# A change to a kernel

A Trainium2 kernel in raw Bass. Each change is traced through the code before it is run; then its result is given, and at the end why.

## The inputs

From the reference program:

~~~python
D_MODEL = 1024
BATCH = 1
SEQ = 2048
DEPTH = 1
DEC_BATCH = 8
DEC_SEQ = 4
PAST_LEN = 16384
PAGE_SIZE = 128
MIX_W = D_MODEL
H_GLA = 4
DV_GLA = MIX_W // 2 // H_GLA
DK_GLA = DV_GLA // 2
GLA_RANK = 16
GLA_TAU = 16.0
H_GDN = 4
DK_GDN = MIX_W // 2 // H_GDN
DV_GDN = DK_GDN
GDN_CONV_W = 4
D_FF = ((8 * D_MODEL // 3) + 127) // 128 * 128
FFN_CONV_W = 3
CHUNK = 32
EPS = 1e-6
GLA_QK = H_GLA * DK_GLA
GLA_V = H_GLA * DV_GLA
GDN_QK = H_GDN * DK_GDN
GDN_V = H_GDN * DV_GDN
GDN_CONV_C = 2 * GDN_QK + GDN_V
IN_SIZES = [GLA_QK, GLA_QK, GLA_V, GLA_V, GLA_RANK, GDN_CONV_C, GDN_V, H_GDN, H_GDN]
N_IN = sum(IN_SIZES)
IN_IDX = list(np.cumsum(IN_SIZES)[:-1].tolist())
kernel_name = "hymba_gla_gdn_convffn_step"
_drawn_inputs = setup_inputs
def setup_inputs(seed: int = 0) -> dict:
    key = jax.random.key(seed)
    ks = jax.random.split(key, 24)
    nrm = jax.random.normal
    f32 = jnp.float32
    dt_min, dt_max = 0.001, 0.1
    dt0 = jnp.exp(jax.random.uniform(ks[13], (DEPTH, H_GDN), f32) * (np.log(dt_max) - np.log(dt_min)) + np.log(dt_min))
    return {
        "x_prompt": nrm(ks[0], (BATCH, SEQ, D_MODEL), f32),
        "x_sample": nrm(ks[1], (DEC_BATCH, DEC_SEQ, D_MODEL), f32),
        "state_gla": 0.3 * nrm(ks[2], (DEPTH, DEC_BATCH, H_GLA, DK_GLA, DV_GLA), f32),
        "state_gdn": 0.1 * nrm(ks[3], (DEPTH, DEC_BATCH, H_GDN, DK_GDN, DV_GDN), f32),
        "state_gdn_conv": nrm(ks[4], (DEPTH, DEC_BATCH, GDN_CONV_W - 1, GDN_CONV_C), f32),
        "state_ffn_conv": nrm(ks[5], (DEPTH, DEC_BATCH, FFN_CONV_W - 1, 2 * D_FF), f32),
        "norm1_g": 1.0 + 0.02 * nrm(ks[6], (DEPTH, D_MODEL), f32),
        "w_in": nrm(ks[7], (DEPTH, D_MODEL, N_IN), f32) * D_MODEL ** -0.5,
        "gla_w_a2": nrm(ks[8], (DEPTH, GLA_RANK, GLA_QK), f32) * GLA_RANK ** -0.5,
        "gla_b_a": 0.1 * nrm(ks[9], (DEPTH, GLA_QK), f32),
        "gla_norm_g": 1.0 + 0.02 * nrm(ks[10], (DEPTH, DV_GLA), f32),
        "gdn_conv_w": nrm(ks[11], (DEPTH, GDN_CONV_W, GDN_CONV_C), f32) * GDN_CONV_W ** -0.5,
        "gdn_a_log": jnp.log(jax.random.uniform(ks[12], (DEPTH, H_GDN), f32, 1.0, 16.0)),
        "gdn_dt_bias": dt0 + jnp.log(-jnp.expm1(-dt0)),
        "gdn_norm_g": 1.0 + 0.02 * nrm(ks[14], (DEPTH, DV_GDN), f32),
        "w_out": nrm(ks[15], (DEPTH, MIX_W, D_MODEL), f32) * MIX_W ** -0.5,
        "norm2_g": 1.0 + 0.02 * nrm(ks[16], (DEPTH, D_MODEL), f32),
        "w_up": nrm(ks[17], (DEPTH, D_MODEL, 2 * D_FF), f32) * D_MODEL ** -0.5,
        "ffn_conv_w": nrm(ks[18], (DEPTH, FFN_CONV_W, 2 * D_FF), f32) * FFN_CONV_W ** -0.5,
        "w_down": nrm(ks[19], (DEPTH, D_FF, D_MODEL), f32) * D_FF ** -0.5,
        "norm_f_g": 1.0 + 0.02 * nrm(ks[20], (D_MODEL,), f32),
    }
def setup_inputs(seed=0):
    import zlib
    import numpy as np
    out = dict(_drawn_inputs(seed))
    spreads = {}
    factors = {'gla_norm_g': 6.229, 'gdn_norm_g': 7.196, 'norm2_g': 2.864, 'norm_f_g': 2.95}
    for name, (base, spread) in spreads.items():
        noise = np.random.default_rng([zlib.crc32(name.encode()), seed]).standard_normal(out[name].shape)
        drawn = base * np.exp(spread * noise) if base else spread * noise
        out[name] = __import__('jax').numpy.asarray(drawn.astype(out[name].dtype))
    for name, factor in factors.items():
        out[name] = (out[name] * factor).astype(out[name].dtype)
    return out
~~~

## The kernel

This version passes the check below. Parts that the changes do not touch are left out, as marked.

~~~python
import math
from contextlib import ExitStack
import concourse.bass as bass
from concourse import mybir
F32 = mybir.dt.float32
I32 = mybir.dt.int32
ALU = mybir.AluOpType
ACT = mybir.ActivationFunctionType
AX_X = mybir.AxisListType.X
D = 1024
T = 2048
NB, TS = 8, 4
S = NB * TS
C = 128
TILES = T // C
KT = D // C
# ... lines 17 to 20 left out
CT = QKV // C
# ... lines 22 to 25 left out
O_QA, O_VA, O_GA, O_LOW, O_QKV, O_Z, O_BETA, O_DEC = 0, 512, 1024, 1536, 1552, 3088, 3600, 3604
# ... lines 27 to 34 left out
DFF = 2816
FT = DFF // C
ALL = T + S
UB = 5
UW = ALL // UB
YT = TILES + 1
def mixers(nc, x_prompt, x_sample, state_gla, state_gdn, state_conv, norm1_g, w_in, w_a2, b_a,
           gla_g, conv_w, a_log, dt_bias, gdn_g, mix_t,
           gla_p, gdn_p, conv_p, gla_s, gdn_s, conv_s):
    with ExitStack() as ctx:
        def sb(name, shape, dt=F32):
            return ctx.enter_context(nc.sbuf_tensor(name, shape, dt))
        bank = [ctx.enter_context(nc.psum_tensor(f"mixer_bank{i}", [C, 512], F32)) for i in range(8)]
        w = sb("w_in_sb", [C, KT, NIN])
        ident = sb("ident", [C, C])
# ... lines 50 to 91 left out
        cv = sb("cv", [C, CT, C])
        th = sb("th", [C, CT, C])
# ... lines 94 to 121 left out
        mq_gla = after_w(8192, 2 * NB * S, 2, NB, S)
        mq_gdn = after_w(8704, H * NB * S, H, NB, S)
# ... lines 124 to 131 stand in the diff
        s_x_loaded = sem("x_loaded")
        s_masks_made = sem("masks_made")
# ... lines 134 to 152 left out
        s_tap = sem("tap")
# ... lines 154 to 247 left out
        def _(sp):
# ... lines 249 to 256 left out
            for p in range(3):
                cols = slice(p * 512, p * 512 + 512)
# ... lines 259 to 310 left out
        def _(gp):
# ... lines 312 to 351 left out
            def mixer(t, n, sample):
# ... lines 353 to 372 left out
                half = (len(levels) + 1) // 2
# ... lines 374 to 672 left out
                def fill(i, j):
                    for part in range(i, j):
                        project(m, part, C)
# ... lines 676 to 830 left out
                def fill(g):
                    if g == 0:
                        act.wait_ge(s_turned, 5 * n)
                        act.wait_ge(s_va_copied, n)
                        act.wait_ge(s_d_rel, n)
                        act.wait_ge(s_gates_silu, 2 * n)
                        act.wait_ge(s_gates_tanh, 3 * n)
                    evacuate(m, g, C)
# ... lines 839 to 851 left out
        def _(dve):
# ... lines 853 to 863 left out
            def mixer(t, n, sample, front):
# ... lines 865 to 940 left out
                for tap in (2, 3):
                    if tap:
                        dve.wait_ge(s_tap, 4 * t + tap)
                    for c in range(CT):
                        if sample:
                            src = cx[:, c, 0:NB * 7].rearrange("p (b i) -> p b i", b=NB)[:, :, tap:tap + TS]
                            dst = cv[:, c, 0:S].rearrange("p (b i) -> p b i", b=NB)
                        else:
                            src, dst = cx[:, c, tap:tap + C], cv[:, c, :]
# ... lines 950 to 971 left out
                half = (len(levels) + 1) // 2
# ... lines 973 to 1076 left out
                for a in range(len(levels)):
                    last = a == len(levels) - 1
# ... lines 1079 to 1109 left out
                dve.tensor_reduce(o_ss[0:N, 1, :], osq[1][0:N, :, :], AX_X, ALU.add).then_inc(s_o_summed, 1)
# ... lines 1111 to 1121 left out
                if sample:
# ... lines 1123 to 1136 left out
                    for pos in range(8):
# ... lines 1138 to 1140 left out
                        dve.tensor_tensor(hs_gla[r, h, 4 * q:4 * q + 4, :], hs_gla[r, h, 4 * q:4 * q + 4, :],
                                          heads(3 + pos % 2)[r], ALU.add).then_inc(s_sg_new, 1)
                    for pos in range(8):
                        h, q = divmod(pos, 2)
                        dve.wait_ge(s_sd_done, TILES + pos + 1)
                        dve.tensor_tensor(hs_gdn[:, h, 4 * q:4 * q + 4, :], hs_gdn[:, h, 4 * q:4 * q + 4, :],
                                          heads(pos % 2), ALU.add).then_inc(s_sd_new, 1)
# ... lines 1148 to 1159 left out
            with dve.Fori(1, TILES - 1) as t:
                later = dve.snap(t + 3)
                mixer(t, dve.snap(t + 1), False, (lambda: front_norm(later, C), lambda: front_out(later, C)))
            mixer(TILES - 1, TILES, False, (lambda: None, lambda: None))
            dve.tensor_copy(cx[:, :, 0:NB * 7].rearrange("p c (b i) -> p c b i", b=NB)[:, :, :, 0:3],
# ... lines 1165 to 1171 stand in the diff
        bank = [ctx.enter_context(nc.psum_tensor(f"out_bank{i}", [C, 512], F32)) for i in range(8)]
        wo = sb("wo", [C, KT, D])
        g2 = sb("g2", [C, KT])
        mx = [sb(f"mx{i}", [C, KT, C]) for i in range(2)]
        yn = [sb(f"yn{i}", [C, D]) for i in range(2)]
# ... lines 1177 to 1180 left out
        def sem(name):
            return ctx.enter_context(nc.semaphore(name))
        s_wo_loaded = sem("wo_loaded")
        s_x_in = sem("x_in")
# ... lines 1185 to 1193 left out
        s_y_lned = sem("y_lned")
        s_y_rsed = sem("y_rsed")
# ... lines 1196 to 1201 stand in the diff
        def _(sp):
            sp.dma_start(mx[0][:, :, :], mix_t.rearrange("(k p) n -> p k n", p=C)[:, :, 0:C])\
                .then_inc(s_mx_loaded[0], 16)
            for k in range(KT):
                sp.dma_start(wo[:, k, :], w_out[k * C:(k + 1) * C, :]).then_inc(s_wo_loaded, 16)
            sp.wait_ge(s_made_eps, 1)
            sp.dma_start(y[:, 0:TILES, :], x_prompt.rearrange("(t p) d -> p t d", p=C)).then_inc(s_x_in, 16)
            sp.dma_start(y[0:S, TILES, :], x_sample).then_inc(s_x_in, 16)
            sp.dma_start(g2[:, :], norm2_g.rearrange("(k p) -> p k", p=C), allow_slow_non_contiguous=True).then_inc(s_x_in, 16)
            sp.dma_start(stage[0:3, :], ffn_w).then_inc(s_cw_staged, 16)
            sp.dma_start(stage[3:19, :], state_ffn).then_inc(s_cw_staged, 16)
            src = mix_t.rearrange("(k p) n -> p k n", p=C)
            sp.dma_start(mx[1][:, :, :], src[:, :, C:2 * C]).then_inc(s_mx_loaded[1], 16)
            with sp.Fori(0, TILES // 2 - 1) as i:
                n = sp.snap(2 * i)
                sp.wait_ge(s_out_done, n + 1)
                sp.dma_start(mx[0][:, :, :], src[:, :, bass.ds((n + 2) * C, C)]).then_inc(s_mx_loaded[0], 16)
                sp.wait_ge(s_out_done, n + 2)
# ... lines 1220 to 1227 stand in the diff
                             pattern=[[-1, C]], channel_multiplier=1).then_inc(s_made_ident, 1)
        @block.tensor
        def _(pe):
# ... lines 1231 to 1239 left out
            def turn(t, p):
                pe.wait_ge(s_y_normed, t + 1)
                if not isinstance(t, int) or t >= 2:
                    pe.wait_ge(s_hn_kept, t - 1)
# ... lines 1244 to 1253 left out
            pe.wait_ge(s_wo_loaded, 16 * KT)
# ... lines 1255 to 1268 left out
        def _(act):
            def norm(n):
# ... lines 1271 to 1278 left out
                act.activation(y_rs[:, :], y_ln[:, :], ACT.Exp, scale=-0.5).then_inc(s_y_rsed, 1)
# ... lines 1280 to 1289 left out
        def _(dve):
            def tile(t, p, N):
                dve.wait_ge(s_out_done, t + 1)
                yt = y[:, bass.ds(t, 1), :]
                for e in range(2):
                    v = yt[:, :, e * 512:e * 512 + 512].rearrange("p t d -> p (t d)")
                    dve.tensor_tensor(v, v, bank[2 * p + e][:, :], ALU.add).then_inc(s_y_new, 1)
# ... lines 1297 to 1301 left out
            def keep(t, p, N):
                dve.wait_ge(s_y_turned, t + 1)
                for b in range(2):
                    x = dve.tensor_tensor(hn[:, 4 * b:4 * b + 4, bass.ds(t * C, N)],
                                          bank[4 + 2 * p + b][:, :].rearrange("p (k i) -> p k i", k=4)[:, :, 0:N],
                                          g2[:, 4 * b:4 * b + 4].unsqueeze(2).to_broadcast([C, 4, N]), ALU.mult)
                x.then_inc(s_hn_kept, 1)
            dve.memset(eps[:, :], EPS)
            dve.memset(y[:, TILES, :], 0.0).then_inc(s_made_eps, 1)
            dve.wait_ge(s_x_in, 48)
# ... lines 1312 to 1315 left out
            keep(1, 1, C)
            with dve.Fori(1, TILES // 2) as i:
                n = dve.snap(2 * i)
                tile(n + 1, 1, C)
                keep(n, 0, C)
# ... lines 1321 to 1351 stand in the diff
        s_mtanh = sem("mtanh")
        s_msilu = sem("msilu")
# ... lines 1354 to 1359 stand in the diff
        s_f_sq = sem("f_sq")
        s_f_rsed = sem("f_rsed")
        s_f_out = sem("f_out")
        s_y_stored = sem("y_stored")
# ... lines 1364 to 1399 stand in the diff
                sp.dma_start(ffn_p[r].rearrange("(f c) -> f c", c=C), tailt[:, r, :])\
                    .then_inc(s_tails_stored, 16)
            sp.dma_start(ffn_s.rearrange("r (f c) -> f r c", c=C), tailt[:, 2:, :])\
                .then_inc(s_tails_stored, 16)
            with sp.Fori(0, TILES) as t:
# ... lines 1405 to 1407 left out
            sp.wait_ge(s_f_out, YT)
            sp.dma_start(y_s, y[0:S, TILES, :]).then_inc(s_y_stored, 16)
            sp.wait_ge(s_y_stored, 16 * YT)
# ... lines 1411 to 1472 stand in the diff
                         bank[r][0:2 * FT, :].rearrange("p (r c) -> p r c", c=C))
# ... lines 1474 to 1480 stand in the diff
                    act.wait_ge(s_f_sq, t - 1)
                act.activation(act_[t % 2][0:N, 0:D], y[0:N, t, :], ACT.Square, accum_out=f_ss[0:N, t:t + 1])\
                    .then_inc(s_f_sq, 1)
            act.wait_ge(s_f_sq, YT)
            act.activation(f_ln[:, :], f_ss[:, :], ACT.Ln, scale=1.0 / D, bias=eps[:, :]).then_inc(s_f_sq, 1)
            act.wait_ge(s_f_sq, YT + 1)
# ... lines 1487 to 1569 stand in the diff
                N = S if t == TILES else C
                dve.scalar_tensor_tensor(out=y[0:N, t, :], in0=y[0:N, t, :], scalar=f_rs[0:N, t:t + 1],
                                         in1=gf[0:N, :], op0=ALU.mult, op1=ALU.mult).then_inc(s_f_out, 1)
def hybrid_layer(nc, x_prompt, x_sample, state_gla, state_gdn, state_gdn_conv, state_ffn_conv,
                 norm1_g, w_in, gla_w_a2, gla_b_a, gla_norm_g, gdn_conv_w, gdn_a_log, gdn_dt_bias,
                 gdn_norm_g, w_out, norm2_g, w_up, ffn_conv_w, w_down, norm_f_g,
# ... lines 1576 to 1582 stand in the diff
           norm1_g[0], w_in[0], gla_w_a2[0], gla_b_a[0], gla_norm_g[0], gdn_conv_w[0],
           gdn_a_log[0], gdn_dt_bias[0], gdn_norm_g[0], mix_t,
           gla_p[0, 0],
# ... lines 1586 to 1599 stand in the diff
        "gdn_dt_bias", "gdn_norm_g", "w_out", "norm2_g", "w_up", "ffn_conv_w", "w_down", "norm_f_g"]
_OUTS = [(1, T, D), (NB, TS, D), (1, 1, H, DKA, DV), (1, 1, H, DV, DV), (1, 1, 3, QKV),
         (1, 1, 2, 2 * DFF), (1, NB, H, DKA, DV), (1, NB, H, DV, DV), (1, NB, 3, QKV),
         (1, NB, 2, 2 * DFF)]
def kernel(**inputs):
    import numpy as _np
# ... lines 1606 to 1612 stand in the diff
        arrays[f"in_{name}_dram"] = a
        args.append(nc.dram_tensor(f"in_{name}_dram", a.shape, _mybir.dt.from_np(a.dtype),
                                   kind="ExternalInput").ap())
    for i, shape in enumerate(_OUTS):
        args.append(nc.dram_tensor(f"out_{i}_dram", shape, F32, kind="ExternalOutput").ap())
# ... lines 1618 to 1620 left out
~~~

## The check

Each version is built for the chip and then run in the instruction-level simulator with its race detector on. The run must end, and the outputs must be finite and agree with the reference within bounds. A version can fail by a data race, a semaphore race, a deadlock, NaN or inf, wrong values, a read of memory that it has not written, or a refusal by the build. The simulator fills memory that was never written with NaN and refuses most reads of bytes that still belong to an earlier tile.

## Change 1, to the kernel above

~~~diff
--- before.py
+++ after.py
@@ -124,8 +124,10 @@
         mw_gdn = after_w(9728, H * NB * S, H, NB, S)
         mk_gla = after_w(10752, NB * 2 * C, NB, 2 * C)
         mk_gdn = after_w(12800, NB * H * DV, NB, H, DV)
+        taken = []
         def sem(name):
-            return ctx.enter_context(nc.semaphore(name))
+            taken.append(ctx.enter_context(nc.semaphore(name)))
+            return taken[-1]
         s_w_loaded = sem("w_loaded")
         s_consts_loaded = sem("consts_loaded")
         s_taps_loaded = sem("taps_loaded")
@@ -1165,7 +1167,8 @@
                             cw[:, :, 4:28].rearrange("p c (b i) -> p c b i", b=NB))\
                 .then_inc(s_halo_kept, 1)
             mixer(TILES, TILES + 1, True, (lambda: None, lambda: None))
-def out_projection(nc, x_prompt, x_sample, w_out, norm2_g, ffn_w, state_ffn, mix_t, y, hn, cwt, ident):
+    return range(taken[0].num, taken[-1].num + 1)
+def out_projection(nc, x_prompt, x_sample, w_out, norm2_g, ffn_w, state_ffn, mix_t, hn_t, y, hn, cwt, ident, spent):
     with ExitStack() as ctx:
         def sb(name, shape, dt=F32):
             return ctx.enter_context(nc.sbuf_tensor(name, shape, dt))
@@ -1196,6 +1199,7 @@
         s_y_normed = sem("y_normed")
         s_y_turned = sem("y_turned")
         s_hn_kept = sem("hn_kept")
+        s_hn_stored = sem("hn_stored")
         block = ctx.enter_context(nc.Block())
         PER = 22
         @block.sync
@@ -1220,8 +1224,17 @@
                 sp.dma_start(mx[1][:, :, :], src[:, :, bass.ds((n + 3) * C, C)]).then_inc(s_mx_loaded[1], 16)
             sp.wait_ge(s_out_done, TILES - 1)
             sp.dma_start(mx[0][:, :, 0:S], src[:, :, T:T + S]).then_inc(s_mx_loaded[0], 16)
+            dst = hn_t.rearrange("(k p) n -> p k n", p=C)
+            with sp.Fori(0, TILES // 4) as i:
+                sp.wait_ge(s_hn_kept, sp.snap(4 * i + 4))
+                cols = bass.ds(i * 4 * C, 4 * C)
+                sp.dma_start(dst[:, :, cols], hn[:, :, cols]).then_inc(s_hn_stored, 16)
+            sp.wait_ge(s_hn_kept, YT)
+            sp.dma_start(dst[:, :, T:T + S], hn[:, :, T:T + S]).then_inc(s_hn_stored, 16)
+            sp.wait_ge(s_hn_stored, 16 * (TILES // 4 + 1))
         @block.gpsimd
         def _(gp):
+            gp.sem_clear(spent)
             gp.memset(ident[:, :], 0.0).then_inc(s_made_ident, 1)
             gp.wait_ge(s_made_ident, 1)
             gp.affine_select(out=ident[:, :], in_=ident[:, :], compare_op=ALU.not_equal, fill=1.0, base=0,
@@ -1321,31 +1334,54 @@
                 tile(n + 2, 0, C)
                 keep(n + 1, 1, C)
             keep(TILES, 0, S)
-def mlp(nc, w_up, w_down, norm_f_g, y, hn, cwt, ident, y_p, y_s, ffn_p, ffn_s):
+def mlp(nc, w_up, w_down, norm_f_g, hn_t, y, cwt, ident, y_p, y_s, ffn_p, ffn_s):
     with ExitStack() as ctx:
         def sb(name, shape, dt=F32):
             return ctx.enter_context(nc.sbuf_tensor(name, shape, dt))
+        PASSES = ((0, 2, 256, 0, 8), (T // 2, 3, 176, 8, 9))
+        J0 = (0, 2 * FT)
+        Q0 = (0, 16 * FT)
+        PW = T // 2 + S
+        HK = KT // 2
+        B11, B21, B22, T1, T2, T3, T4 = range(7)
+        S1, S2, S3, S4 = range(4)
         bank = [ctx.enter_context(nc.psum_tensor(f"mlp_bank{i}", [C, 512], F32)) for i in range(8)]
+        run_bank, p_bank, q_bank = bank[0:2], bank[2], bank[3]
+        xb = sb("xb", [C, 7, HK, 528])
         wu = [sb(f"wu{i}", [C, 2, KT, C]) for i in range(2)]
-        wd = sb("wd", [C, D])
-        raw = [sb(f"raw{e}", [C, 2 + T]) for e in range(2)]
-        raws = [sb(f"raws{e}", [C, NB, 2 + TS]) for e in range(2)]
+        ws = [sb(f"ws{i}", [C, 4, HK, C]) for i in range(2)]
+        wd = [sb(f"wd{i}", [C, D]) for i in range(2)]
+        raw = [[sb(f"raw{i}{e}", [C, 2 + PW]) for e in range(2)] for i in range(2)]
+        raws = [[sb(f"raws{i}{e}", [C, NB, 2 + TS]) for e in range(2)] for i in range(2)]
+        halo = sb("halo", [C, 2, FT, 2])
         cf = [sb(f"cf{i}", [C, 2, 19]) for i in range(2)]
-        cv = [sb(f"mcv{e}", [C, UW]) for e in range(2)]
-        th = sb("mth", [C, UW])
-        act_ = [sb(f"act{i}", [C, ALL]) for i in range(2)]
+        cv = [sb(f"mcv{e}", [C, 512]) for e in range(2)]
+        th = sb("mth", [C, 512])
+        act_ = [sb(f"act{i}", [C, PW]) for i in range(2)]
         tails = sb("tails", [C, 2 + 2 * NB, 2 * FT])
-        tailt = sb("tailt", [2 * FT, 2 + 2 * NB, C])
+        tailt = xb[:, :, :, :].rearrange("p b k n -> p (b k n)")[0:2 * FT, 0:(2 + 2 * NB) * C]\
+            .rearrange("p (r c) -> p r c", c=C)
         gf = wu[0][:, 0, :, :].rearrange("p k c -> p (k c)")
         f_ss, f_ln, f_rs = (sb(x, [C, YT]) for x in ("f_ss", "f_ln", "f_rs"))
         eps = sb("eps_mlp", [C, 1])
         def sem(name):
             return ctx.enter_context(nc.semaphore(name))
+        s_x_in = [sem(f"x_in_group{g}") for g in range(3)]
+        s_xt_made = sem("xt_made")
+        s_xt_step = sem("xt_step")
         s_wu_loaded = [sem("wu_loaded0"), sem("wu_loaded1")]
-        s_wd_loaded = sem("wd_loaded")
+        s_ws_step = sem("ws_step")
+        s_ws_made = sem("ws_made")
+        s_wd_loaded = [sem("wd_loaded0"), sem("wd_loaded1")]
         s_gf_loaded = sem("gf_loaded")
-        s_up_done = sem("up_done")
-        s_up_out = sem("up_out")
+        s_m1, s_m2, s_m3, s_m4, s_m5, s_m6, s_m7 = (sem(f"product{i}") for i in range(1, 8))
+        s_m1_out = sem("m1_out")
+        s_u2_out = sem("u2_out")
+        s_u3_out = sem("u3_out")
+        s_c21_out = sem("c21_out")
+        s_p_added = sem("p_added")
+        s_q1_added = sem("q1_added")
+        s_q2_added = sem("q2_added")
         s_cf_made = sem("cf_made")
         s_zeros_made = sem("zeros_made")
         s_mtap = sem("mtap")
@@ -1354,6 +1390,7 @@
         s_act_made = sem("act_made")
         s_down_done = sem("down_done")
         s_y_added = sem("y_added")
+        s_raws_made = sem("raws_made")
         s_tails_kept = sem("tails_kept")
         s_tails_turned = sem("tails_turned")
         s_tails_out = sem("tails_out")
@@ -1364,36 +1401,60 @@
         s_tails_stored = sem("tails_stored")
         s_gp_held_mlp = sem("gp_held_mlp")
         block = ctx.enter_context(nc.Block())
-        NG = 2 * UB
-        ND = 2 * YT
-        LAST = UW - S
-        def schedule(engine, up, down):
-            up(0, 0)
-            up(1, 1)
-            down(0, 0)
-            with engine.Fori(1, FT // 2) as i:
-                f = engine.snap(2 * i)
-                up(f, 0)
-                down(f - 1, 1)
-                up(f + 1, 1)
-                down(f, 0)
-            down(FT - 1, 1)
-        def later(f, k=1):
-            return not isinstance(f, int) or f >= k
+        END_J = 5 * FT
+        END_Q = 2 * YT * FT
+        def group(ps, f, j):
+            return J0[ps] + PASSES[ps][1] * f + j
+        def fixed(f, k):
+            return isinstance(f, int) and f < k
+        def two_before(ps, f):
+            if fixed(f, 2):
+                return 0 if ps == 0 else 2 * (FT - 1 + f)
+            return J0[ps] + PASSES[ps][1] * (f - 1)
         @block.sync
         def _(sp):
-            def up(f, p):
-                if later(f, 2):
-                    sp.wait_ge(s_up_done, NG * (f - 1))
+            def x_blocks(ps):
+                t0, G, N, _, _ = PASSES[ps]
+                src = hn_t.rearrange("(k p) n -> p k n", p=C)
+                if ps:
+                    sp.wait_ge(s_m3, J0[ps])
+                for g in range(G):
+                    for half, part, slot in ((0, 0, B11), (1, 0, B21), (0, 1, T3), (1, 1, B22)):
+                        c0 = t0 + 2 * N * g + N * part
+                        sp.dma_start(xb[:, slot, :, g * N:(g + 1) * N],
+                                     src[:, half * HK:(half + 1) * HK, c0:c0 + N]).then_inc(s_x_in[g], 16)
+            def up(ps, f, p):
+                if two_before(ps, f) is not 0:
+                    sp.wait_ge(s_m3, two_before(ps, f))
                 for e in range(2):
                     sp.dma_start(wu[p][:, e, :, :], w_up.rearrange("(k p) n -> p k n", p=C)
                                  [:, :, bass.ds(e * DFF + f * C, C)]).then_inc(s_wu_loaded[p], 16)
-            def down(f, p):
-                if later(f):
-                    sp.wait_ge(s_down_done, ND * f)
-                sp.dma_start(wd[:, :], w_down[bass.ds(f * C, C), :]).then_inc(s_wd_loaded, 16)
-            schedule(sp, up, down)
-            sp.wait_ge(s_up_done, NG * FT)
+            def down(ps, f, p):
+                ND = 2 * PASSES[ps][4]
+                if not fixed(f, 2):
+                    sp.wait_ge(s_down_done, Q0[ps] + ND * (f - 1))
+                elif ps:
+                    sp.wait_ge(s_down_done, 16 * (FT - 1 + f))
+                sp.dma_start(wd[p][:, :], w_down[bass.ds(f * C, C), :]).then_inc(s_wd_loaded[p], 16)
+            def loop(ps):
+                with sp.Fori(1, FT // 2) as i:
+                    f = sp.snap(2 * i)
+                    up(ps, f, 0)
+                    down(ps, f - 1, 1)
+                    up(ps, f + 1, 1)
+                    down(ps, f, 0)
+                down(ps, FT - 1, 1)
+            up(0, 0, 0)
+            x_blocks(0)
+            up(0, 1, 1)
+            down(0, 0, 0)
+            loop(0)
+            up(1, 0, 0)
+            x_blocks(1)
+            up(1, 1, 1)
+            down(1, 0, 0)
+            loop(1)
+            sp.wait_ge(s_m3, END_J)
             sp.dma_start(gf, norm_f_g.partition_broadcast(C)).then_inc(s_gf_loaded, 16)
             sp.wait_ge(s_tails_out, 3)
             for r in range(2):
@@ -1411,62 +1472,128 @@
             sp.wait_ge(s_tails_stored, 16 * 3)
         @block.tensor
         def _(pe):
-            def up(f, p):
-                pe.wait_ge(s_wu_loaded[p], 16 * (f - p) + 32)
-                for u in range(UB):
-                    for e in range(2):
-                        q = 2 * u + e
-                        if q >= 4 or later(f):
-                            pe.wait_ge(s_up_out, NG * f + q - 3)
-                        for k in range(KT):
-                            x = pe.matmul(bank[(q + 2 * p) % 4][:, 0:UW], wu[p][:, e, k, :], hn[:, k, u * UW:(u + 1) * UW],
-                                          start=(k == 0), stop=(k == KT - 1))
-                        x.then_inc(s_up_done, 1)
-            def down(f, p):
-                pe.wait_ge(s_act_made, UB * (f + 1))
-                pe.wait_ge(s_wd_loaded, 16 * (f + 1))
-                for t in range(YT):
-                    N = S if t == TILES else C
-                    for e in range(2):
-                        q = 2 * t + e
-                        if q >= 4 or later(f):
-                            pe.wait_ge(s_y_added, ND * f + q - 3)
-                        pe.matmul(bank[4 + (q + 2 * p) % 4][0:N, :], act_[p][:, t * C:t * C + N],
-                                  wd[:, e * 512:e * 512 + 512], start=True, stop=True)\
-                            .then_inc(s_down_done, 1)
-            schedule(pe, up, down)
-            pe.wait_ge(s_tails_kept, FT)
-            pe.wait_ge(s_y_added, ND * FT)
+            def product(out, left, slot, ps, g, first):
+                N = PASSES[ps][2]
+                for k in range(HK):
+                    x = pe.matmul(out[:, 0:N], left[:, k, :], xb[:, slot, k, g * N:(g + 1) * N],
+                                  start=first and k == 0, stop=k == HK - 1,
+                                  skip_group_check=not first)
+                return x
+            def m1(ps, f, p, g):
+                J = group(ps, f, g)
+                if not (fixed(f, 1) and ps == 0):
+                    pe.wait_ge(s_c21_out, J - 1)
+                if fixed(f, 1):
+                    pe.wait_ge(s_x_in[g], 64 * (1 + ps))
+                product(run_bank[(p * ps + g) % 2], wu[p][:, 0, 0:HK, :], B11, ps, g, True).then_inc(s_m1, 1)
+            def up(ps, f, p, fill):
+                G = PASSES[ps][1]
+                pe.wait_ge(s_wu_loaded[p], 16 * (f - p) + 32 + 16 * FT * ps)
+                pe.wait_ge(s_ws_made, FT * ps + f + 1)
+                a12, a22 = wu[p][:, 0, HK:KT, :], wu[p][:, 1, HK:KT, :]
+                for g in range(G):
+                    J = group(ps, f, g)
+                    run = run_bank[(p * ps + g) % 2]
+                    if g == 0:
+                        m1(ps, f, p, g)
+                    if not (fixed(f, 1) and ps == 0 and g == 0):
+                        pe.wait_ge(s_p_added, J)
+                    product(p_bank, a12, B21, ps, g, True).then_inc(s_m2, 1)
+                    if fixed(f, 1):
+                        pe.wait_ge(s_xt_made, 2 * ps + g + 1)
+                    pe.wait_ge(s_m1_out, J + 1)
+                    product(run, ws[p][:, S2, :, :], T2, ps, g, False).then_inc(s_m6, 1)
+                    if not (fixed(f, 1) and ps == 0 and g == 0):
+                        pe.wait_ge(s_q2_added, J)
+                    product(q_bank, ws[p][:, S1, :, :], T1, ps, g, True).then_inc(s_m5, 1)
+                    pe.wait_ge(s_u2_out, J + 1)
+                    product(run, ws[p][:, S3, :, :], T3, ps, g, False).then_inc(s_m7, 1)
+                    if g + 1 < G:
+                        m1(ps, f, p, g + 1)
+                    else:
+                        fill()
+                    pe.wait_ge(s_u3_out, J + 1)
+                    product(run, a22, T4, ps, g, False).then_inc(s_m4, 1)
+                    pe.wait_ge(s_q1_added, J + 1)
+                    product(q_bank, ws[p][:, S4, :, :], B22, ps, g, False).then_inc(s_m3, 1)
+            def down(ps, f, p, first, last):
+                _, G, _, tile0, tiles = PASSES[ps]
+                if first == 0:
+                    pe.wait_ge(s_act_made, group(ps, f, G))
+                    pe.wait_ge(s_wd_loaded[p], 8 * (f - p) + 16 + 8 * FT * ps)
+                for q in range(first, min(last, 2 * tiles)):
+                    t, e = divmod(q, 2)
+                    N = S if tile0 + t == TILES else C
+                    n = Q0[ps] + 2 * tiles * f + q
+                    if not (fixed(f, 1) and ps == 0 and q < 4):
+                        pe.wait_ge(s_y_added, n - 3)
+                    pe.matmul(bank[4 + (q + 2 * p * ps) % 4][0:N, :], act_[p][:, t * C:t * C + N],
+                              wd[p][:, e * 512:e * 512 + 512], start=True, stop=True).then_inc(s_down_done, 1)
+            for ps in range(2):
+                up(ps, 0, 0, lambda: None)
+                up(ps, 1, 1, lambda: down(ps, 0, 0, 0, 2))
+                down(ps, 0, 0, 2, 18)
+                with pe.Fori(1, FT // 2) as i:
+                    f = pe.snap(2 * i)
+                    up(ps, f, 0, lambda: down(ps, f - 1, 1, 0, 2))
+                    down(ps, f - 1, 1, 2, 18)
+                    up(ps, f + 1, 1, lambda: down(ps, f, 0, 0, 2))
+                    down(ps, f, 0, 2, 18)
+                down(ps, FT - 1, 1, 0, 18)
+            pe.wait_ge(s_tails_kept, 2 * FT)
+            pe.wait_ge(s_y_added, END_Q)
             for r in range(2 + 2 * NB):
                 b, c = divmod(r, 6)
-                if r % 6 == 0:
-                    pe.wait_ge(s_up_out, NG * FT)
                 x = pe.transpose(bank[b + c // 4 * 4][0:2 * FT, c % 4 * C:c % 4 * C + C], tails[:, r, :],
                                  ident[:, :])
                 if c == 5:
                     x.then_inc(s_tails_turned, 1)
         @block.scalar
         def _(act):
-            def up(f, p):
-                for u in range(UB):
-                    for e in range(2):
-                        q = 2 * u + e
-                        act.wait_ge(s_up_done, NG * f + q + 1)
-                        if later(f):
-                            act.wait_ge(s_act_made, UB * (f - 1) + min(u + 2, UB))
-                            if u == UB - 1:
-                                act.wait_ge(s_tails_kept, f)
-                        n = LAST if u == UB - 1 else UW
-                        x = act.copy(raw[e][:, 2 + u * UW:2 + u * UW + n], bank[(q + 2 * p) % 4][:, 0:n])
-                        if u == UB - 1:
-                            x = act.copy(raws[e][:, :, 2:2 + TS],
-                                         bank[(q + 2 * p) % 4][:, n:UW].rearrange("p (b i) -> p b i", b=NB))
-                        x.then_inc(s_up_out, 1)
-                    act.wait_ge(s_mtap, 6 * (UB * f + u) + 3)
-                    if u or later(f):
-                        act.wait_ge(s_act_made, UB * f + u)
-                    act.activation(th[:, :], cv[0][:, :], ACT.Tanh, scale=0.5).then_inc(s_mtanh, 1)
-            schedule(act, up, lambda f, p: None)
+            def m1_out(ps, f, p, g):
+                N = PASSES[ps][2]
+                c0 = 2 + 2 * N * g
+                J = group(ps, f, g)
+                if g == 0 and two_before(ps, f) is not 0:
+                    act.wait_ge(s_act_made, two_before(ps, f))
+                    act.wait_ge(s_tails_kept, FT * ps + f - 1)
+                act.wait_ge(s_m1, J + 1)
+                act.copy(raw[p][0][:, c0:c0 + N], run_bank[(p * ps + g) % 2][:, 0:N]).then_inc(s_m1_out, 1)
+            def tanh(ps, f, g):
+                n = 2 * PASSES[ps][2]
+                J = group(ps, f, g)
+                act.wait_ge(s_mtap, 6 * J + 3)
+                if not (fixed(f, 1) and ps == 0 and g == 0):
+                    act.wait_ge(s_act_made, J)
+                act.activation(th[:, 0:n], cv[0][:, 0:n], ACT.Tanh, scale=0.5).then_inc(s_mtanh, 1)
+            def up(ps, f, p):
+                _, G, N, _, _ = PASSES[ps]
+                for g in range(G):
+                    J = group(ps, f, g)
+                    run = run_bank[(p * ps + g) % 2]
+                    c0 = 2 + 2 * N * g
+                    if g == 0:
+                        m1_out(ps, f, p, 0)
+                        if not fixed(f, 1):
+                            tanh(ps, f - 1, G - 1)
+                    act.wait_ge(s_m6, J + 1)
+                    act.copy(raw[p][0][:, c0 + N:c0 + 2 * N], run[:, 0:N]).then_inc(s_u2_out, 1)
+                    act.wait_ge(s_m7, J + 1)
+                    act.copy(raw[p][1][:, c0 + N:c0 + 2 * N], run[:, 0:N]).then_inc(s_u3_out, 1)
+                    if g + 1 < G:
+                        m1_out(ps, f, p, g + 1)
+                    act.wait_ge(s_m4, J + 1)
+                    act.copy(raw[p][1][:, c0:c0 + N], run[:, 0:N]).then_inc(s_c21_out, 1)
+                    if g + 1 < G:
+                        tanh(ps, f, g)
+            for ps in range(2):
+                up(ps, 0, 0)
+                up(ps, 1, 1)
+                with act.Fori(1, FT // 2) as i:
+                    f = act.snap(2 * i)
+                    up(ps, f, 0)
+                    up(ps, f + 1, 1)
+                tanh(ps, FT - 1, PASSES[ps][1] - 1)
             for r in range(3):
                 act.wait_ge(s_tails_turned, r + 1)
                 act.copy(tailt[:, 6 * r:6 * r + 4, :],
@@ -1474,7 +1601,7 @@
                 act.copy(tailt[:, 6 * r + 4:6 * r + 6, :],
                          bank[r + 4][0:2 * FT, 0:2 * C].rearrange("p (r c) -> p r c", c=C))\
                     .then_inc(s_tails_out, 1)
-            act.wait_ge(s_y_added, ND * FT)
+            act.wait_ge(s_y_added, END_Q)
             for t in range(YT):
                 N = S if t == TILES else C
                 if t >= 2:
@@ -1487,83 +1614,193 @@
             act.activation(f_rs[:, :], f_ln[:, :], ACT.Exp, scale=-0.5).then_inc(s_f_rsed, 1)
         @block.gpsimd
         def _(gp):
-            def up(f, p):
-                if later(f, 2):
-                    gp.wait_ge(s_act_made, UB * (f - 1))
+            def x_sums(ps):
+                _, G, N, _, _ = PASSES[ps]
+                for g in range(G):
+                    b = [xb[:, i, :, g * N:(g + 1) * N] for i in range(7)]
+                    step = 3 * (2 * ps + g)
+                    gp.wait_ge(s_x_in[g], 64 * (1 + ps))
+                    gp.tensor_tensor(b[T1], b[T3], b[B11], ALU.subtract).then_inc(s_xt_step, 1)
+                    gp.wait_ge(s_xt_step, step + 1)
+                    gp.tensor_tensor(b[T2], b[B22], b[T1], ALU.subtract).then_inc(s_xt_step, 1)
+                    gp.tensor_tensor(b[T3], b[B22], b[T3], ALU.subtract).then_inc(s_xt_step, 1)
+                    gp.wait_ge(s_xt_step, step + 3)
+                    gp.tensor_tensor(b[T4], b[B21], b[T2], ALU.subtract).then_inc(s_xt_made, 1)
+            def weight_sums(ps, f, p):
+                gp.wait_ge(s_wu_loaded[p], 16 * (f - p) + 32 + 16 * FT * ps)
+                if two_before(ps, f) is not 0:
+                    gp.wait_ge(s_m3, two_before(ps, f))
+                step = 3 * (FT * ps + f)
+                a11, a12 = wu[p][:, 0, 0:HK, :], wu[p][:, 0, HK:KT, :]
+                a21, a22 = wu[p][:, 1, 0:HK, :], wu[p][:, 1, HK:KT, :]
+                s = [ws[p][:, i, :, :] for i in range(4)]
+                gp.tensor_tensor(s[S1], a21, a22, ALU.add).then_inc(s_ws_step, 1)
+                gp.tensor_tensor(s[S3], a11, a21, ALU.subtract).then_inc(s_ws_step, 1)
+                gp.wait_ge(s_ws_step, step + 2)
+                gp.tensor_tensor(s[S2], s[S1], a11, ALU.subtract).then_inc(s_ws_step, 1)
+                gp.wait_ge(s_ws_step, step + 3)
+                gp.tensor_tensor(s[S4], a12, s[S2], ALU.subtract).then_inc(s_ws_made, 1)
+            def taps(ps, f, p):
+                if two_before(ps, f) is not 0:
+                    gp.wait_ge(s_act_made, two_before(ps, f))
+                    gp.wait_ge(s_tails_kept, FT * ps + f - 1)
+                F = FT * ps + f
                 gp.sem_inc(s_gp_held_mlp, 1)
                 gp.tensor_copy(cf[p][:, 0:1, :], cwt[:, bass.ds(f, 1), :])
                 gp.tensor_copy(cf[p][:, 1:2, :], cwt[:, bass.ds(f + FT, 1), :]).then_inc(s_cf_made, 1)
-                gp.wait_ge(s_cf_made, 2 * f + 1)
-                if later(f):
-                    gp.wait_ge(s_act_made, UB * f)
+                gp.wait_ge(s_cf_made, 2 * F + 1)
                 gp.sem_inc(s_gp_held_mlp, 1)
                 for e in range(2):
-                    x = gp.tensor_copy(raws[e][:, :, 0:2], cf[p][:, e, 3:19].rearrange("p (b r) -> p b r", b=NB))
+                    if ps:
+                        gp.tensor_copy(raw[p][e][:, 0:2].unsqueeze(1), halo[:, e, bass.ds(f, 1), :])
+                    x = gp.tensor_copy(raws[p][e][:, :, 0:2], cf[p][:, e, 3:19].rearrange("p (b r) -> p b r", b=NB))
                 x.then_inc(s_cf_made, 1)
-                gp.wait_ge(s_up_out, NG * (f + 1))
+            def keep(ps, f, p):
+                G = PASSES[ps][1]
+                J = group(ps, f, G)
+                gp.wait_ge(s_q2_added, J)
+                gp.wait_ge(s_c21_out, J)
+                gp.sem_inc(s_gp_held_mlp, 1)
+                if ps == 0:
+                    for e in range(2):
+                        x = gp.tensor_copy(halo[:, e, bass.ds(f, 1), :], raw[p][e][:, T // 2:T // 2 + 2].unsqueeze(1))
+                    x.then_inc(s_tails_kept, 1)
+                    return
+                for e in range(2):
+                    x = gp.tensor_copy(raws[p][e][:, :, 2:2 + TS],
+                                       raw[p][e][:, 2 + T // 2:2 + PW].rearrange("p (b i) -> p b i", b=NB))
+                x.then_inc(s_raws_made, 1)
+                gp.wait_ge(s_raws_made, f + 1)
                 gp.sem_inc(s_gp_held_mlp, 1)
                 for e in range(2):
                     c = slice(e * FT, e * FT + FT)
-                    gp.tensor_copy(tails[:, 0:2, c][:, :, bass.ds(f, 1)], raw[e][:, T:T + 2].unsqueeze(2))
+                    gp.tensor_copy(tails[:, 0:2, c][:, :, bass.ds(f, 1)], raw[p][e][:, T // 2:T // 2 + 2].unsqueeze(2))
                     x = gp.tensor_copy(tails[:, 2:, c][:, :, bass.ds(f, 1)]
                                        .rearrange("p (b r) o -> p b (r o)", b=NB),
-                                       raws[e][:, :, TS:TS + 2])
+                                       raws[p][e][:, :, TS:TS + 2])
                 x.then_inc(s_tails_kept, 1)
-            schedule(gp, up, lambda f, p: None)
+            def step(ps, f, p):
+                taps(ps, f, p)
+                weight_sums(ps, f + 1, 1 - p)
+                keep(ps, f, p)
+            for ps in range(2):
+                weight_sums(ps, 0, 0)
+                x_sums(ps)
+                step(ps, 0, 0)
+                step(ps, 1, 1)
+                with gp.Fori(1, FT // 2 - 1) as i:
+                    f = gp.snap(2 * i)
+                    step(ps, f, 0)
+                    step(ps, f + 1, 1)
+                step(ps, FT - 2, 0)
+                taps(ps, FT - 1, 1)
+                keep(ps, FT - 1, 1)
         @block.vector
         def _(dve):
-            def up(f, p):
-                dve.wait_ge(s_cf_made, 2 * (f + 1))
-                for u in range(UB):
-                    last = u == UB - 1
-                    n = LAST if last else UW
-                    c0 = u * UW
-                    for e in range(2):
-                        dve.wait_ge(s_up_out, NG * f + 2 * u + e + 1)
-                        for tap in range(3):
-                            if tap:
-                                dve.wait_ge(s_mtap, 6 * (UB * f + u) + 3 * e + tap)
-                            elif e == 0 and (u or later(f)):
-                                dve.wait_ge(s_act_made, UB * f + u)
-                            w = cf[p][:, e, tap:tap + 1]
-                            parts = [(cv[e][:, 0:n], raw[e][:, c0 + tap:c0 + tap + n])]
-                            if last:
-                                parts.append((cv[e][:, n:UW].rearrange("p (b i) -> p b i", b=NB),
-                                              raws[e][:, :, tap:tap + TS]))
-                            for dst, src in parts:
-                                if tap == 0:
-                                    x = dve.tensor_scalar(dst, src, w, None, ALU.mult)
-                                else:
-                                    x = dve.scalar_tensor_tensor(out=dst, in0=src, scalar=w, in1=dst,
-                                                                 op0=ALU.mult, op1=ALU.add)
-                            x.then_inc(s_mtap, 1)
-                    dve.wait_ge(s_mtanh, UB * f + u + 1)
-                    dve.scalar_tensor_tensor(out=cv[0][:, :], in0=th[:, :], scalar=1.0, in1=cv[0][:, :],
-                                             op0=ALU.add, op1=ALU.mult).then_inc(s_msilu, 1)
-                    dve.wait_ge(s_msilu, UB * f + u + 1)
-                    dve.wait_ge(s_mtap, 6 * (UB * f + u + 1))
-                    if later(f, 2):
-                        dve.wait_ge(s_down_done, ND * (f - 1))
-                    dve.scalar_tensor_tensor(out=act_[p][:, c0:c0 + UW], in0=cv[0][:, :], scalar=0.5,
-                                             in1=cv[1][:, :], op0=ALU.mult, op1=ALU.mult)\
-                        .then_inc(s_act_made, 1)
-            def down(f, p):
-                for t in range(YT):
-                    N = S if t == TILES else C
+            def add(ps, f, p, g):
+                N = PASSES[ps][2]
+                J = group(ps, f, g)
+                c0 = 2 + 2 * N * g
+                dve.wait_ge(s_m2, J + 1)
+                dve.wait_ge(s_m1_out, J + 1)
+                v = raw[p][0][:, c0:c0 + N]
+                dve.tensor_tensor(v, v, p_bank[:, 0:N], ALU.add).then_inc(s_p_added, 1)
+                dve.wait_ge(s_m5, J + 1)
+                dve.wait_ge(s_u3_out, J + 1)
+                v = raw[p][1][:, c0 + N:c0 + 2 * N]
+                dve.tensor_tensor(v, v, q_bank[:, 0:N], ALU.add).then_inc(s_q1_added, 1)
+                dve.wait_ge(s_m3, J + 1)
+                dve.wait_ge(s_u2_out, J + 1)
+                v = raw[p][0][:, c0 + N:c0 + 2 * N]
+                dve.tensor_tensor(v, v, q_bank[:, 0:N], ALU.add).then_inc(s_q2_added, 1)
+            def conv(ps, f, p, g):
+                _, G, N, _, _ = PASSES[ps]
+                J = group(ps, f, g)
+                c0 = 2 * N * g
+                sample = ps == 1 and g == G - 1
+                n = 2 * N - S if sample else 2 * N
+                if g == 0:
+                    dve.wait_ge(s_cf_made, 2 * (FT * ps + f + 1))
+                dve.wait_ge(s_q2_added, J + 1)
+                if sample:
+                    dve.wait_ge(s_raws_made, f + 1)
+                for e in range(2):
+                    if e:
+                        dve.wait_ge(s_c21_out, J + 1)
+                    for tap in range(3):
+                        if tap:
+                            dve.wait_ge(s_mtap, 6 * J + 3 * e + tap)
+                        elif e == 0 and not (fixed(f, 1) and ps == 0 and g == 0):
+                            dve.wait_ge(s_act_made, J)
+                        w = cf[p][:, e, tap:tap + 1]
+                        parts = [(cv[e][:, 0:n], raw[p][e][:, c0 + tap:c0 + tap + n])]
+                        if sample:
+                            parts.append((cv[e][:, n:n + S].rearrange("p (b i) -> p b i", b=NB),
+                                          raws[p][e][:, :, tap:tap + TS]))
+                        for dst, src in parts:
+                            if tap == 0:
+                                x = dve.tensor_scalar(dst, src, w, None, ALU.mult)
+                            else:
+                                x = dve.scalar_tensor_tensor(out=dst, in0=src, scalar=w, in1=dst,
+                                                             op0=ALU.mult, op1=ALU.add)
+                        x.then_inc(s_mtap, 1)
+                dve.wait_ge(s_mtanh, J + 1)
+                dve.scalar_tensor_tensor(out=cv[0][:, 0:2 * N], in0=th[:, 0:2 * N], scalar=1.0,
+                                         in1=cv[0][:, 0:2 * N], op0=ALU.add, op1=ALU.mult).then_inc(s_msilu, 1)
+                dve.wait_ge(s_msilu, J + 1)
+                dve.wait_ge(s_mtap, 6 * (J + 1))
+                if g == 0:
+                    ND = 2 * PASSES[ps][4]
+                    if not fixed(f, 2):
+                        dve.wait_ge(s_down_done, Q0[ps] + ND * (f - 1))
+                    elif ps:
+                        dve.wait_ge(s_down_done, 16 * (FT - 1 + f))
+                dve.scalar_tensor_tensor(out=act_[p][:, c0:c0 + 2 * N], in0=cv[0][:, 0:2 * N], scalar=0.5,
+                                         in1=cv[1][:, 0:2 * N], op0=ALU.mult, op1=ALU.mult)\
+                    .then_inc(s_act_made, 1)
+            def up(ps, f, p):
+                G = PASSES[ps][1]
+                for g in range(G):
+                    add(ps, f, p, g)
+                    if g + 1 < G:
+                        conv(ps, f, p, g)
+            def last_conv(ps, f, p):
+                conv(ps, f, p, PASSES[ps][1] - 1)
+            def down(ps, f, p):
+                _, _, _, tile0, tiles = PASSES[ps]
+                for t in range(tiles):
+                    N = S if tile0 + t == TILES else C
                     for e in range(2):
                         q = 2 * t + e
-                        dve.wait_ge(s_down_done, ND * f + q + 1)
-                        if q == 0 and later(f):
-                            dve.wait_ge(s_y_added, ND * f)
-                        v = y[0:N, t, e * 512:e * 512 + 512]
-                        dve.tensor_tensor(v, v, bank[4 + (q + 2 * p) % 4][0:N, :], ALU.add).then_inc(s_y_added, 1)
+                        n = Q0[ps] + 2 * tiles * f
+                        dve.wait_ge(s_down_done, n + q + 1)
+                        if q == 0 and not (fixed(f, 1) and ps == 0):
+                            dve.wait_ge(s_y_added, n)
+                        v = y[0:N, tile0 + t, e * 512:e * 512 + 512]
+                        dve.tensor_tensor(v, v, bank[4 + (q + 2 * p * ps) % 4][0:N, :], ALU.add)\
+                            .then_inc(s_y_added, 1)
             dve.memset(eps[:, :], EPS)
             dve.memset(f_ss[:, :], 1.0)
-            for e in range(2):
-                x = dve.memset(raw[e][:, 0:2], 0.0)
+            for i in range(2):
+                for e in range(2):
+                    x = dve.memset(raw[i][e][:, 0:2], 0.0)
             x.then_inc(s_zeros_made, 1)
             dve.wait_ge(s_zeros_made, 1)
-            schedule(dve, up, down)
+            for ps in range(2):
+                up(ps, 0, 0)
+                last_conv(ps, 0, 0)
+                up(ps, 1, 1)
+                down(ps, 0, 0)
+                last_conv(ps, 1, 1)
+                with dve.Fori(1, FT // 2) as i:
+                    f = dve.snap(2 * i)
+                    up(ps, f, 0)
+                    down(ps, f - 1, 1)
+                    last_conv(ps, f, 0)
+                    up(ps, f + 1, 1)
+                    down(ps, f, 0)
+                    last_conv(ps, f + 1, 1)
+                down(ps, FT - 1, 1)
             dve.wait_ge(s_f_rsed, 1)
             dve.wait_ge(s_gf_loaded, 16)
             for t in range(YT):
@@ -1576,7 +1813,7 @@
                  y_p, y_s, gla_p, gdn_p, conv_p, ffn_p, gla_s, gdn_s, conv_s, ffn_s):
     mix_t = nc.dram_tensor("mix_t", (D, T + S), F32, kind="Internal").ap()
     xp, xs = x_prompt[0], x_sample.rearrange("b t d -> (b t) d")
-    mixers(nc, xp, xs,
+    spent = mixers(nc, xp, xs,
            state_gla[0].rearrange("b h k v -> h k b v"),
            state_gdn[0].rearrange("b h k v -> h k b v"),
            state_gdn_conv[0].rearrange("b r c -> (b r) c"),
@@ -1586,14 +1823,15 @@
            gdn_p[0, 0].rearrange("h k v -> k h v"), conv_p[0, 0],
            gla_s[0].rearrange("b h k v -> h k b v"),
            gdn_s[0].rearrange("b h k v -> h k b v"), conv_s[0])
+    hn_t = nc.dram_tensor("hn_t", (D, T + S), F32, kind="Internal").ap()
     with ExitStack() as ctx:
         y = ctx.enter_context(nc.sbuf_tensor("y", [C, YT, D], F32))
-        hn = ctx.enter_context(nc.sbuf_tensor("hn", [C, KT, ALL], F32))
         cwt = ctx.enter_context(nc.sbuf_tensor("cwt", [C, 2 * FT, 19], F32))
         ident = ctx.enter_context(nc.sbuf_tensor("ident_mlp", [C, C], F32))
-        out_projection(nc, xp, xs, w_out[0], norm2_g[0], ffn_conv_w[0],
-                       state_ffn_conv[0].rearrange("b r c -> (b r) c"), mix_t, y, hn, cwt, ident)
-        mlp(nc, w_up[0], w_down[0], norm_f_g, y, hn, cwt, ident, y_p[0],
+        with nc.sbuf_tensor("hn", [C, KT, ALL], F32) as hn:
+            out_projection(nc, xp, xs, w_out[0], norm2_g[0], ffn_conv_w[0],
+                           state_ffn_conv[0].rearrange("b r c -> (b r) c"), mix_t, hn_t, y, hn, cwt, ident, spent)
+        mlp(nc, w_up[0], w_down[0], norm_f_g, hn_t, y, cwt, ident, y_p[0],
             y_s.rearrange("b t d -> (b t) d"), ffn_p[0, 0], ffn_s[0].rearrange("b r c -> (b r) c"))
 _INS = ["x_prompt", "x_sample", "state_gla", "state_gdn", "state_gdn_conv", "state_ffn_conv",
         "norm1_g", "w_in", "gla_w_a2", "gla_b_a", "gla_norm_g", "gdn_conv_w", "gdn_a_log",
@@ -1606,7 +1844,7 @@
     import concourse.bacc as _bacc
     from concourse import mybir as _mybir
     from concourse.bass_utils import run_bass_kernel_spmd as _run
-    nc = _bacc.Bacc("TRN2", target_bir_lowering=False, num_devices=1)
+    nc = _bacc.Bacc("TRN2", target_bir_lowering=False, num_devices=1, dynamic_dma_scratch_size=1024)
     arrays, args = {}, []
     for name in _INS:
         a = _np.ascontiguousarray(inputs[name])
~~~

### Trace

1. The hunks, in order.
- `mixers`: `sem` collects its semaphores in `taken`, and the function returns a range of semaphore numbers.
- `out_projection`: takes `hn_t` and `spent`. It adds `s_hn_stored`, five stores of `hn` to DRAM, and `gp.sem_clear(spent)`.
- `mlp` buffers: `PASSES`, `xb` of seven slots, `ws`, a doubled `wd`, `raw` and `raws`, `halo`, and `tailt` as a view of `xb`. Banks become two run banks, `p_bank`, `q_bank` and four for the down products.
- `mlp` semaphores: `s_x_in` (three), `s_xt_*`, `s_ws_*`, `s_m1` to `s_m7`, the copy and add counters, and `s_raws_made`.
- `mlp` engines: all five streams are rewritten for two passes of seven products each.
- `hybrid_layer`: `hn` closes before `mlp`, and `hn_t` is a DRAM tensor.
- `kernel`: `dynamic_dma_scratch_size=1024`.

2. Does SBUF hold the new `mlp`? Per partition in bytes: `y` 69632, `cwt` 3344, `ident` 512, `xb` 7·4·528·4 = 59136, `wu` 16384, `ws` 16384, `wd` 8192, `raw` 4·1058·4 = 16928, `raws` 768, `halo` 352, `cf` 304, `cv` 4096, `th` 2048, `act_` 8448, `tails` 3168, the three statistics 204, `eps` 4. The sum is 209904. The Trainium skill's SBUF page gives 224 KiB active and about 208 KiB (212992) after a 16 KiB descriptor scratch. The sum fits even with the full scratch, and the new argument asks for less.

3. Is the algebra right? `x_blocks` puts B12 in slot `T3`. `x_sums` forms T1 = B12 − B11, T2 = B22 − T1, then T3 = B22 − B12 in place, then T4 = B21 − T2. `weight_sums` forms S1 = A21 + A22, S3 = A11 − A21, S2 = S1 − A11, S4 = A12 − S2. The run bank holds M1, then +M6 (U2), +M7 (U3), +M4. With this sign of T4 the last is U3 + A22·T4 = C21. `q_bank` holds M5, which makes C22 = U3 + M5, then M5 + M3, which makes C12 = U2 + M5 + M3. `p_bank` makes C11 = M1 + M2. The seven products give the four blocks.

4. Can a start flag clear another open group? The PSUM page says that `first_mm` clears the bits of the whole bank in the quadrants it writes. Within one f, M1 of the next group goes out before M4 of the present one, so the run banks must differ. In pass 0 `(p * ps + g) % 2` gives 0,1 for every f. In pass 1 it gives 0,1,0 for p=0 and 1,0,1 for p=1. The banks alternate throughout, and pass 0 ends on 1 while pass 1 begins on 0. `pe.wait_ge(s_c21_out, J - 1)` covers the bank's last user, J−2. M5 starts `q_bank` after `pe.wait_ge(s_q2_added, J)`. The accumulation holds.

5. Do the weight counts agree? `s_wu_loaded[p]` gains 32 per f of its parity, so 16·(f−p)+32, with 11·32 = 352 = `16 * FT` carried into pass 1. `s_wd_loaded[p]`: 8·(f−p)+16, with 176 carried. J runs over 2·22 = 44 groups and then 66, to `END_J` = 110. `Q0` is 352, and 352 + 18·22 = 748 = `END_Q`. Those constants agree with their increments.

6. Can a reload overtake a reader of `wu`? `up` on the sync queue waits for `s_m3` at `two_before`: for f=2 in pass 0 that is 2, both groups of f=0. M4 reads `a22` before M3, and the TensorE page says that matmuls complete in program order. GpSimd's sums on those bytes precede `s_ws_made`, which the products wait for. For pass 1, f=0 waits 42 and f=1 waits 44. No overlap appears.

7. Does pass 0 get going? PE: M1 (x_in[0] ≥ 64), M2, `s_xt_made` ≥ 1, M6, M5, M7, M1 of g=1 (x_in[1] ≥ 64), M4, M3. ACT and DVE supply `s_m1_out`, `s_u2_out`, `s_u3_out` and `s_q1_added` in the order asked for. For f=1 the fill `down(0, 0, 0, 0, 2)` waits for `s_act_made` ≥ 2. DVE runs `last_conv(ps, 0, 0)` before `up(ps, 1, 1)`, and its tanh comes from ACT right after `m1_out` of f=1, whose M1 PE has already issued. No cycle there. A middle trip, f=10: J = 20 and 21, `s_act_made` ≥ 20 for the fill of f=9, supplied by the previous `last_conv`. At f=21 the last group is J=43, so `s_m3` reaches 44.

8. Do the counts of `s_x_in` hold in pass 1? The list has three semaphores, one per group. `x_blocks` issues four DMAs per group, each `.then_inc(s_x_in[g], 16)`, 64 in all. `PASSES[0]` has G=2, so `x_blocks(0)` increments only `s_x_in[0]` and `s_x_in[1]`. `PASSES[1]` has G=3, so after `x_blocks(1)` the values are 128, 128 and 64. The readers ask for `64 * (1 + ps)` whatever g is: 64 in pass 0, 128 in pass 1. For g=2 in pass 1 that is 128 against a final value of 64.

9. Is there another increment that could make up the 64? In the printed `mlp` only `x_blocks` increments this list, and it is called twice. The list is new in `mlp`, while the omitted lines are unchanged. `out_projection` has its own `s_x_in`, a different object. So nothing adds to it.

10. Who stalls? GpSimd, in `x_sums(1)` at g=2, executes `gp.wait_ge(s_x_in[g], 64 * (1 + ps))` with 128 and never passes. Its next work, `step(1, 0, 0)`, never runs, so `s_cf_made` stays at 44 and DVE's `conv(1, 0, 0, 0)`, which needs 2·23 = 46, stops as well. PE issues the same unmeetable wait in `m1(1, 0, 0, 2)`, reached from group 1 with `g + 1 < G`. The sync queue loads f=0 and 1 and then waits at `s_m3` ≥ 47 for f=2, which never arrives. All engines stop, on every schedule.

11. Does something earlier fail? The stores of `hn` wait for `s_hn_kept` at 4, 8, 12, 16 and `YT`, which `keep` supplies, and the final `s_hn_stored` wait takes the full 16·5. The next function reads `hn_t` after that block. `x_blocks(1)` overwrites `xb` after `s_m3` ≥ 44, past all of pass 0's products, and GpSimd's sums came before those. `halo` is written for every f in pass 0 before `taps` reads it.

12. `gp.sem_clear(spent)` is the remaining question. It clears the numbers that `mixers` used. Whether `out_projection` is given those same numbers again is builder behaviour that is not printed, and the Trainium skill does not say. If they are fresh, the clear touches nothing live. If they are reused, increments from the sync queue would not be ordered with it. This is possible, not shown.

13. Weighing. The wait for 128 on `s_x_in[2]` is certain: it can only reach 64. The clear is merely an open possibility. The forecast is a hang at the start of the second pass, with GpSimd and TensorE waiting for input blocks that are already loaded but counted from the wrong base.

Verdict before the run: it deadlocks (chance of passing: 3 in 100).

### Result

The version deadlocked.

~~~text
DeadlockException: Deadlock detected!
simulate(): machine quiescent with 25 timeline(s) still parked — deadlock:
  The program has branches, so an instruction said to be still to come may never run.
  Core 0: PL is stuck at I-6283 (TensorTensor, kernel.py:1623): x_in_group2 (Sem233) is 64 and must be >= 128. Everything found on this core that adds to it has run; SP I-4248 (DMACopy, kernel.py:1424) is the last in program order.
  Core 0: DVE is stuck at I-7129 (EventSemaphore, just before kernel.py:1742): cf_made (Sem211) is 44 and must be >= 46. PL I-6293 (TensorCo
~~~

## Trying a fix

Steps 8 to 10 found it: PL's line shows `x_in_group2` at 64, needing 128; DVE's shows `cf_made` at 44, needing 46; the rest is cut. Both `s_x_in[g]` waits, in `x_sums` and `m1`, must count pass 0 only for groups it loaded.

~~~diff
--- before.py
+++ after.py
@@ -1485,5 +1485,5 @@
                     pe.wait_ge(s_c21_out, J - 1)
                 if fixed(f, 1):
-                    pe.wait_ge(s_x_in[g], 64 * (1 + ps))
+                    pe.wait_ge(s_x_in[g], 64 * (1 + (ps if g < PASSES[0][1] else 0)))
                 product(run_bank[(p * ps + g) % 2], wu[p][:, 0, 0:HK, :], B11, ps, g, True).then_inc(s_m1, 1)
             def up(ps, f, p, fill):
@@ -1620,5 +1620,5 @@
                     b = [xb[:, i, :, g * N:(g + 1) * N] for i in range(7)]
                     step = 3 * (2 * ps + g)
-                    gp.wait_ge(s_x_in[g], 64 * (1 + ps))
+                    gp.wait_ge(s_x_in[g], 64 * (1 + (ps if g < PASSES[0][1] else 0)))
                     gp.tensor_tensor(b[T1], b[T3], b[B11], ALU.subtract).then_inc(s_xt_step, 1)
                     gp.wait_ge(s_xt_step, step + 1)
~~~

Groups 0 and 1 still wait for 64 and then 128. Group 2 waits for 64, the full count of its four loads, on both readers. The `s_xt_step` and `s_xt_made` bases already count two groups for pass 0. The printed counts of pass 1 agree, and no space changes. What remains is a second fault that the hang hid in pass 1 or in the closing part, such as a race or wrong values; that seems the lesser likelihood. Chance of passing: 84 in 100.

The patched version passed the check.

The run confirms that both waits can now be met; it was not a run on a chip. The patch cures the fault, adds no order and gives up no overlap or part of the change. Groups 0 and 1 ask for what they asked for before. By the code `m1` needs its edit as much as `x_sums`, though no run tested either edit alone. The printed code shows no further place to mend.

## Why change 1 failed

A wait for more than the sum of all the increments that its semaphore ever receives never ends. The rule comes from the code, and both runs agree with it. Before the change `mlp` read `hn` straight from SBUF, with no input loads to count, so its products had no such wait. A chip would hang as well, since nothing there adds the missing increments (not run).

The trace in hindsight. The forecast was right. Step 8 decided it, with 128, 128 and 64, and step 9 closed the search for another increment.

Step 10 is false in "PE issues the same unmeetable wait in `m1(1, 0, 0, 2)`". ACT stops first, in `tanh(1, 0, 0)`, because DVE's taps for J=44 never run. `s_u2_out` then stays at 45, while PE in group 1 (J=45) needs 46 before M7, ahead of `m1` for g=2. By the code, PE parks there. Step 13's "GpSimd and TensorE waiting for input blocks" repeats the error.

Step 12's doubt about `gp.sem_clear(spent)` rested on unprinted builder behaviour. The patched version keeps that clear; its simulator pass settles nothing for a chip.

To carry over. When a semaphore per group is kept across passes with different group counts, sum the increments each index receives over all passes before trusting a wait written as a multiple of the pass number.
